# A change to a kernel

A Trainium2 kernel in raw Bass. Each change is traced through the code before it is run; then its result is given, and at the end why.

## The inputs

From the reference program:

~~~python
D_MODEL = 1024
BATCH = 1
SEQ = 256
DEPTH = 2
N_MIXERS = 3
CHUNK = 64
D_FF = 2816
LN_EPS = 1e-5
NORM_EPS = 1e-6
DN_ALPHA = (2 * DEPTH) ** 0.25
DN_BETA = (8 * DEPTH) ** -0.25
GLA_HEADS = 4
GLA_DK = D_MODEL // (2 * GLA_HEADS)
GLA_DV = D_MODEL // GLA_HEADS
GLA_KEY = GLA_HEADS * GLA_DK
GLA_VAL = GLA_HEADS * GLA_DV
GLA_RANK = 16
GLA_TAU = 16.0
GLA_SPLITS = (GLA_KEY, GLA_KEY, GLA_VAL, GLA_VAL, GLA_RANK)
RET_HEADS = 4
RET_DK = D_MODEL // RET_HEADS
RET_DV = 2 * D_MODEL // RET_HEADS
RET_KEY = RET_HEADS * RET_DK
RET_VAL = RET_HEADS * RET_DV
RET_SPLITS = (RET_KEY, RET_KEY, RET_VAL, RET_VAL)
ROPE_BASE = 10000.0
SSD_INNER = 2 * D_MODEL
SSD_HEADDIM = 64
SSD_HEADS = SSD_INNER // SSD_HEADDIM
SSD_GROUPS = 4
SSD_HPG = SSD_HEADS // SSD_GROUPS
SSD_STATE = 128
SSD_CONV = 4
SSD_CONV_DIM = SSD_INNER + 2 * SSD_GROUPS * SSD_STATE
SSD_SPLITS = (SSD_INNER, SSD_CONV_DIM, SSD_HEADS)
N_LAYERS_A = len(range(0, DEPTH, N_MIXERS))
DEPTH_2 = 1
HEAD_DIM = 64
def setup_inputs(seed=0):
    out = dict(first_inputs(seed))
    for name, value in second_inputs(seed + 1).items():
        if name != "x":
            out[name + "_2"] = value
    return out
def setup_inputs(seed=0):
    import zlib
    import numpy as np
    out = dict(_drawn_inputs(seed))
    spreads = {}
    factors = {'gla_b_gate': 5.616,
     'gla_norm_g': 8.0,
     'ret_norm_g': 24.624,
     'b_forget_2': 64.0,
     'ln1_b_2': 2.925,
     'ln2_b_2': 2.869}
    for name, (base, spread) in spreads.items():
        noise = np.random.default_rng([zlib.crc32(name.encode()), seed]).standard_normal(out[name].shape)
        drawn = base * np.exp(spread * noise) if base else spread * noise
        out[name] = __import__('jax').numpy.asarray(drawn.astype(out[name].dtype))
    for name, factor in factors.items():
        out[name] = (out[name] * factor).astype(out[name].dtype)
    return out
~~~

## The kernel

This version passes the check below. Parts that the changes do not touch are left out, as marked.

~~~python
from contextlib import ExitStack
import concourse.bass as bass
import numpy as np
from concourse import mybir
F32 = mybir.dt.float32
F32R = mybir.dt.float32r
U32 = mybir.dt.uint32
ALU = mybir.AluOpType
ACT = mybir.ActivationFunctionType
AX_X = mybir.AxisListType.X
P = 128
D = 1024
TOK = 256
TB = TOK // P
KC = D // P
NCOL = 512
TILE = 2048
POOL_COLS = 1024
RING = 3
# ... lines 20 to 22 left out
GLA_HEADS, GLA_DK, GLA_DV, GLA_RANK, GLA_TAU = 4, 128, 256, 16, 16.0
CHUNK = 64
RET_HEADS, RET_DK, RET_DV = 4, 256, 512
HEADS, HEAD_DIM = 8, 64
IDX_HEADS = 16
# ... lines 28 to 37 left out
GLA_UNITS, RET_UNITS, SEC_UNITS = 6, 12, 11
N_FFN0 = 0
N_GLA = N_FFN0 + FFN_TILES
N_GLA_OUT = N_GLA + 2 * GLA_UNITS
# ... lines 42 to 52 left out
def build(nc, io):
    ctx = ExitStack()
    with ctx:
        def sb(name, shape, dt=F32, where=ctx):
            return where.enter_context(nc.sbuf_tensor(name, shape, dt))
        def sem(name):
            return ctx.enter_context(nc.semaphore(name))
# ... lines 60 to 66 left out
        rstd = sb("rstd", [P, 8])
        minus_half = sb("minus_half", [P, 8])
        g_bg = sb("gla_b_gate", [P, GLA_HEADS])
# ... lines 70 to 75 left out
        x_hi, x_lo = x_both[:, :, 0, :], x_both[:, :, 1, :]
# ... lines 77 to 80 left out
        ident, tri, later_of, ones = (cst[:, i, :] for i in range(4))
        squares = sb("squares", [P, D])
        bank = ctx.enter_context(nc.psum_tensor("psum", [P, 8, NCOL], F32))
        acc = bank[:, 0:4, :]
# ... lines 85 to 93 left out
        with ExitStack() as ph:
            g_qT = sb("gla_qT", [P, GLA_HEADS, TOK], F32, ph)
            g_kT = sb("gla_kT", [P, GLA_HEADS, TOK], F32, ph)
            g_v = sb("gla_v", [P, TB, D], F32, ph)
            g_r = sb("gla_r", [P, TB, D], F32, ph)
            g_z = sb("gla_z", [P, GLA_HEADS, TOK], F32, ph)
# ... lines 100 to 103 left out
            g_end = sb("gla_exp_to_end", [P, GLA_HEADS, TOK], F32, ph)
            g_kend = sb("gla_k_end", [P, TB, GLA_HEADS * GLA_DK], F32, ph)
            g_s = sb("gla_scores", [P, TB, GLA_HEADS, P], F32, ph)
            g_state = sb("gla_state", [P, 3, GLA_HEADS, GLA_DV], F32, ph)
# ... lines 108 to 115 stand in the diff
            chunk_keep = g_cst[:, 0:TOK]
            chunk_mask = g_cst[:, TOK:TOK + GLA_HEADS * P]
# ... lines 118 to 131 left out
        with ExitStack() as ph:
# ... lines 133 to 141 left out
                a_qi = sb("att_qiT", [P, 8, TOK], F32, sub)
            a_oh = sb("att_out_hi", [P, 12, TOK], F32R, ph)
# ... lines 144 to 151 stand in the diff
            a_sc = sb("att_score", [P, 2, CAUSAL], F32, ph)
            a_top = sb("att_top8", [P, 8], F32, ph)
            a_max = sb("att_max", [P, 2, TB, HEADS], F32, ph)
            a_sum = sb("att_sum", [P, TB, HEADS], F32, ph)
# ... lines 156 to 166 left out
        pair_free = [sem("pair_free0"), sem("pair_free1")]
# ... lines 168 to 171 left out
        var_ready, rstd_ready = sem("var_ready"), sem("rstd_ready")
        xn_ready, resid_ready = sem("xn_ready"), sem("resid_ready")
        rows_loaded = sem("rows_loaded")
        turned, turned_hi, operand_ready = sem("turned"), sem("turned_hi"), sem("operand_ready")
# ... lines 176 to 178 left out
        dve_step, pool_step, act_step = sem("dve_step"), sem("pool_step"), sem("act_step")
        out_stored = sem("out_stored")
        gla_loaded, ret_loaded, att_loaded = sem("gla_loaded"), sem("ret_loaded"), sem("att_loaded")
        low_ready, low_copied, z_ready = sem("low_ready"), sem("low_copied"), sem("z_ready")
# ... lines 183 to 186 left out
        upd_ready, state_ready, gla_o = sem("upd_ready"), sem("state_ready"), sem("gla_o")
        ss_ready, gate_ready, mixed = sem("ss_ready"), sem("gate_ready"), sem("mixed")
# ... lines 189 to 191 left out
        unit_copied = sem("unit_copied")
        small_ready, small_copied = sem("small_ready"), sem("small_copied")
        small_turned, wf_copied, ki_doubled = sem("small_turned"), sem("wf_copied"), sem("ki_doubled")
# ... lines 195 to 200 stand in the diff
        p_turned, pt_act, pt_dve = sem("p_turned"), sem("pt_act"), sem("pt_dve")
# ... lines 202 to 205 left out
        pairs = [work[:, 0:2, :], work[:, 2:4, :]]
        quarter_pair = [pairs[0], pairs[0], pairs[1], pairs[0]]
        ret_hi = lambda c: r_hi2[:, c:c + 2, :] if c < KC else x_hi[:, c - KC:c - KC + 2, :]
        block_acc = lambda tb: acc[:, 2 * tb:2 * tb + 2, :]
# ... lines 210 to 217 left out
        turns, at = {"x": 0}, KC // 2
# ... lines 219 to 222 left out
        groups = ((1, range(0, 4)), (1, range(4, 8)), (0, range(8)))
# ... lines 224 to 332 left out
        def _(act):
# ... lines 334 to 415 left out
            def unit(n, u, out, func=ACT.Copy, scale=1.0):
                split_hi(n + 3)
                act.wait_ge(weights_used, n + 2)
                src = pairs[u % 2]
                ins = nc.scalar.activation(out, src, func, scale=scale)
                ins.then_inc(pair_free[u % 2], 1)
                split_hi(n + 4)
            act.dma_start(ident, io["constants"][:, 0, :]).then_inc(ident_loaded, 16)
# ... lines 424 to 432 left out
            act.dma_start(g_gain[:, :], io["gla_gain"]).then_inc(gla_loaded, 16)
            layer_norm(1, N_GLA)
            n = N_GLA
            act.wait_ge(gla_loaded, 16 * 5)
# ... lines 437 to 443 stand in the diff
            link(nc.scalar.activation(g_t[:, :, :], g_t[:, :, :], ACT.Exp))
            nc.scalar.activation(g_t[:, :, :], g_t[:, :, :], ACT.Ln, bias=1.0).then_inc(ln1p_ready, 1)
            unit(n + 4, 2, as_pair(g_qT[:, :, :]), scale=GLA_DK ** -0.5)
            act.wait_ge(cum_ready, 1)
            nc.scalar.activation(g_up[:, :, :], g_cum[:, :, :], ACT.Exp, scale=1.0 / GLA_TAU)
            nc.scalar.activation(g_dn[:, :, :], g_cum[:, :, :], ACT.Exp, scale=-1.0 / GLA_TAU)
            nc.scalar.activation(g_end[:, :, :], g_end[:, :, :], ACT.Exp, scale=1.0 / GLA_TAU).then_inc(exp_ready, 1)
            unit(n + 6, 3, as_pair(g_kT[:, :, :]))
            split_hi(n + 11)
# ... lines 453 to 466 stand in the diff
            def square_sums(tb):
                for h in range(GLA_HEADS):
                    act.wait_ge(gla_o, 2 * tb + h // 2 + 1)
                    src = acc[:, 2 * tb + h // 2, (h % 2) * GLA_DV:(h % 2 + 1) * GLA_DV]
                    link(nc.scalar.activation(g_junk[:, :], src, ACT.Square,
                                              accum_out=g_ss[:, 4 * tb + h:4 * tb + h + 1]))
                act.sem_inc(var_ready, 1)
            act.wait_ge(weights_used, n + 10)
            nc.scalar.activation(g_r[:, :, 0:512], pairs[0], ACT.Silu).then_inc(pair_free[0], 1)
            gate_copied(4)
# ... lines 477 to 489 stand in the diff
            ffn(N_FFN1, 1)
# ... lines 491 to 502 left out
            act.dma_start(r_gain, io["ret_gain"].to_broadcast([P, RET_DV])).then_inc(ret_loaded, 16)
# ... lines 504 to 506 left out
            def quarter_hi(h):
                for b in range(2):
                    act.wait_ge(turned, turns["ret"] + 2 * h + b + 1)
                    nc.scalar.activation(ret_hi(4 * h + 2 * b), two(quarter_pair[h][:, b, :]), ACT.Copy).then_inc(turned_hi, 1)
# ... lines 511 to 529 left out
            act.dma_start(a_bf[:, :], io["b_forget"].to_broadcast([P, HEADS])).then_inc(att_loaded, 16)
            layer_norm(6, N_SEC)
            n = N_SEC
            def part(u, out, scale=1.0, mid=None):
                split_hi(n + 2 * u + 3)
                if mid:
                    mid()
                act.wait_ge(weights_used, n + 2 * u + 2)
                nc.scalar.activation(out, pairs[u % 2], ACT.Copy, scale=scale).then_inc(pair_free[u % 2], 1)
# ... lines 539 to 543 left out
                                     acc[:, 2 * (p % 2):2 * (p % 2) + 2, :], ACT.Relu).then_inc(relu_done, 1)
# ... lines 545 to 551 stand in the diff
                for h in heads:
                    ins = nc.scalar.activation(a_p[:, h, block_cols(tb)], a_p[:, h, block_cols(tb)], ACT.Exp,
                                               bias=a_max[:, 1, tb, h:h + 1], accum_out=a_sum[:, tb, h:h + 1])
                ins.then_inc(exp_done, 1)
            def pt_copy(br, heads):
                for h in heads:
                    act.wait_ge(p_turned, 8 * br + h + 1)
                    nc.scalar.activation(a_pt[:, h, :], acc[:, h % 4, 0:CAUSAL], ACT.Copy).then_inc(pt_act, 1)
            def out_hi(br):
                act.wait_ge(o_ready, br + 1)
                nc.scalar.activation(as_pair(a_oh[:, 4 * br:4 * br + 4, :]), acc[:, 0:2, :], ACT.Copy).then_inc(o_hi_done, 1)
            def stick_ln(r):
                rows = slice(4 * r, 4 * r + 4)
# ... lines 565 to 567 left out
                nc.scalar.activation(a_pt[:, rows, :], a_pt[:, rows, :], ACT.Ln, bias=1.0).then_inc(sb_ln, 1)
            def stick_exp(r):
                rows = slice(4 * r, 4 * r + 4)
                act.wait_ge(sb_t, r + 1)
                nc.scalar.activation(a_p[:, rows, :], a_p[:, rows, :], ACT.Exp).then_inc(sb_exp, 1)
            def gate(j):
# ... lines 574 to 578 left out
                ins = nc.scalar.activation(sig_of(half, b), pairs[u % 2], ACT.Sigmoid)
                ins.then_inc(pair_free[u % 2], 1)
# ... lines 581 to 586 stand in the diff
            act.wait_ge(small_ready, 1)
            rows = HEAD_DIM + IDX_HEADS + HEADS
            nc.scalar.activation(a_ki[0:rows, :], acc[0:rows, 0, 0:TOK], ACT.Copy).then_inc(small_copied, 1)
            def copy_small():
                act.wait_ge(small_turned, 1)
                nc.scalar.activation(a_wf[:, :, :], acc[:, 1, 0:64].rearrange("p (t c) -> p t c", t=TB)[:, :, 0:24],
                                     ACT.Copy).then_inc(wf_copied, 1)
                act.dma_start(a_ki[HEAD_DIM:2 * HEAD_DIM, :], a_ki[0:HEAD_DIM, :]).then_inc(ki_doubled, 16)
# ... lines 595 to 598 left out
            nc.scalar.activation(a_lf[:, 1], a_lf[:, 1], ACT.Ln, bias=1.0).then_inc(lf_ln, 1)
# ... lines 600 to 690 left out
        def _(dve):
            step = [0]
            def mark(ins):
                step[0] += 1
                ins.then_inc(dve_step, 1)
                return step[0]
            def link(ins):
                dve.wait_ge(dve_step, mark(ins))
            def split_lo(n, i=0):
                if n >= N_TILES:
                    return
                s = slot_of(n)
                dve.wait_ge(hi_split, i * RING + (n + 1))
                nc.vector.tensor_tensor(w_lo[:, s, :], raw[:, s, :], w_hi[:, s, :].bitcast(F32),
                                        ALU.subtract).then_inc(lo_split, 1)
# ... lines 706 to 823 left out
            def tail_lo(lo, whole, hi, count):
                dve.wait_ge(tail_hi_done, count)
                nc.vector.tensor_tensor(lo[:, :, :], whole[:, :, :], hi[:, :, :].bitcast(F32), ALU.subtract).then_inc(tail_ready, 1)
# ... lines 827 to 830 left out
            link(nc.vector.memset(g_s[:, :, :, :], 0.0))
# ... lines 832 to 839 stand in the diff
            split_lo(n + 6)
            dve.wait_ge(ln1p_ready, 1)
            link(nc.vector.scalar_tensor_tensor(out=g_z[:, :, :], in0=g_z[:, :, :], scalar=0.0, in1=g_t[:, :, :],
                                                op0=ALU.min, op1=ALU.subtract))
# ... lines 844 to 847 left out
            nc.vector.tensor_tensor(g_end[:, :, :].rearrange("p h (c t) -> p (h c) t", t=CHUNK),
                                    cum_c[:, :, CHUNK - 1:CHUNK].to_broadcast([P, 16, CHUNK]), cum_c,
                                    ALU.subtract).then_inc(cum_ready, 1)
# ... lines 851 to 857 left out
            nc.vector.tensor_tensor(g_dn[:, :, :], g_kT[:, :, :], g_dn[:, :, :], ALU.mult).then_inc(dec_ready, 1)
            split_lo(n + 10)
            split_lo(n + 11)
            for tb in range(TB):
# ... lines 862 to 871 stand in the diff
                dve.wait_ge(state_ready, c)
                for h in range(GLA_HEADS):
                    end = c * CHUNK + CHUNK - 1
                    last = nc.vector.scalar_tensor_tensor(out=g_state[:, c, h, :], in0=g_state[:, c - 1, h, :],
# ... lines 876 to 909 stand in the diff
            ffn(N_FFN1, 1)
# ... lines 911 to 917 left out
            for u in range(4):
# ... lines 919 to 921 left out
                for j in range(2):
                    if u:
                        dve.wait_ge(rope_done, 2 * (u - 1) + j + 1)
                    src = pairs[(u + 1) % 2][:, j, :].rearrange("p (b t) -> p b t", b=2)
# ... lines 926 to 1071 left out
            def stick_mask(r):
                dve.wait_ge(sb_exp, r + 1)
                rows = slice(4 * r, 4 * r + 4)
                nc.vector.tensor_tensor(a_p[:, rows, :], a_p[:, rows, :], strict4, ALU.mult).then_inc(sb_a, 1)
            def gate_product(j):
# ... lines 1077 to 1083 left out
                dve.sem_inc(pair_free[u % 2], 1)
# ... lines 1085 to 1092 left out
            link(nc.vector.tensor_tensor(a_lf[:, 0], a_wf[:, :, IDX_HEADS:],
                                         a_bf[:, :].rearrange("p (t h) -> p t h", t=1).to_broadcast([P, TB, HEADS]), ALU.add))
            nc.vector.scalar_tensor_tensor(out=a_lf[:, 1], in0=a_lf[:, 0], scalar=-1.0, in1=a_lf[:, 0],
# ... lines 1096 to 1103 stand in the diff
            split_lo(n + 8)
            index_scores(2)
            split_lo(n + 9)
            index_scores(3)
            index_scores(4)
# ... lines 1109 to 1114 stand in the diff
            pick_largest(1, 4)
            split_lo(n + 13)
# ... lines 1117 to 1222 left out
        def _(pe):
# ... lines 1224 to 1232 left out
            def turn_rows(what, src, tb, banks, ready, value):
                def turn_bank(b):
                    pe.wait_ge(ready, value(b))
                    for j in range(4):
                        c = 4 * b + j
                        ins = nc.tensor.transpose(banks[:, b, j * P:(j + 1) * P], src[:, tb, c * P:(c + 1) * P], ident)
                    ins.then_inc(turned, 1)
                return (lambda: turn_bank(0)), (lambda: turn_bank(1))
# ... lines 1241 to 1279 left out
            def tokens_unit(n, out, i=0, between={}):
                for s in range(2):
                    slot = slot_of(n + s)
                    pe.wait_ge(lo_split, i + (n + s + 1))
                    for k in range(4):
                        c = 4 * s + k
                        if c in between:
                            between[c]()
                        cols = slice(k * NCOL, (k + 1) * NCOL)
                        for tb in range(TB):
                            t = slice(tb * P, (tb + 1) * P)
                            last = three(out[:, tb, :], x_hi[:, c, t], x_lo[:, c, t], w_hi[:, slot, cols], w_lo[:, slot, cols],
                                         c == 0, c == KC - 1)
                    last.then_inc(weights_used, 1)
# ... lines 1294 to 1334 left out
            def down(n, h_hi, h_lo, chunks, first, final, i=0, ready=None):
                slot = slot_of(n)
                pe.wait_ge(lo_split, i + (n + 1))
                for k, c in enumerate(chunks):
                    if ready is not None:
                        pe.wait_ge(operand_ready, ready + c // 2 + 1)
                    for tb in range(TB):
                        t = slice(tb * P, (tb + 1) * P)
                        for half in range(2):
                            cols = slice(k * D + half * NCOL, k * D + (half + 1) * NCOL)
# ... lines 1345 to 1351 stand in the diff
                    for s in range(tiles):
                        slot = slot_of(n + s)
                        pe.wait_ge(lo_split, n + s + 1)
                        pe.wait_ge(ready, value(tb, s))
                        order = [(k, half) for k in range(2) for half in range(2)]
                        if final is not None and s == tiles - 1:
                            order.sort(key=lambda at: at[1])
# ... lines 1359 to 1366 stand in the diff
                            last = three(acc[:, 2 * tb + half, :], h_hi[:, c, t], h_lo[:, c, t], w_hi[:, slot, cols],
                                         w_lo[:, slot, cols], first and s == 0 and k == 0,
                                         final is not None and s == tiles - 1 and k == 1, inner)
                            if final is not None and s == tiles - 1 and k == 1 and (tb, half) != (1, 1):
                                last.then_inc(acc_ready, 1)
                        if tb == TB - 1:
                            last.then_inc(weights_used, 1)
            def turn_hidden(j, cols, banks):
                pe.wait_ge(hid_done, j + 1)
                src = hid[:, :, :].rearrange("p c t -> p (c t)")
                for c in range(cols // P):
                    for tb in range(TB):
                        at = (c % 2) * TOK + tb * P
                        ins = nc.tensor.transpose(banks[:, c // 2, at:at + P], src[:, tb * cols + c * P:tb * cols + (c + 1) * P], ident)
                ins.then_inc(hid_turned, 1)
            def hidden_chunks(slots, each):
                return [(hid_hi, hid_lo, each * s + k) for s in slots for k in range(each)]
            def ffn(n0, f):
# ... lines 1385 to 1408 left out
                block_product(n0 + FFN_TILES - 3, hid_ready, lambda tb, s: j0 + FFN_STEPS - 2 + s, hidden_chunks((2, 0, 1), 2),
                              final=(1, 3, 4, 6)[f])
# ... lines 1411 to 1420 left out
            for c in range(KC):
                last = three(acc[:, 0, 0:TOK], g_tail_hi[:, c, :], g_tail_lo[:, c, :], x_hi[:, c, :], x_lo[:, c, :],
                             c == 0, c == KC - 1)
            last.then_inc(low_ready, 1)
# ... lines 1425 to 1432 stand in the diff
                for tb in range(TB):
                    for h in range(GLA_HEADS):
                        last = nc.tensor.transpose(acc[:, 3 * tb, h * P:(h + 1) * P], g_end[:, h, tb * P:(tb + 1) * P], ident)
                    last.then_inc(kend_turned, 1)
                for tb in range(TB):
                    t = slice(tb * P, (tb + 1) * P)
                    for h in range(GLA_HEADS):
# ... lines 1440 to 1491 stand in the diff
            normed_unit(N_FFN2, pairs[0], 3)
# ... lines 1493 to 1503 left out
            def head_outputs(tb):
                if tb == 0:
                    pe.wait_ge(rs_decayed, RET_HEADS)
                    pe.wait_ge(pair_free[1], 3 + 4)
                else:
                    pe.wait_ge(ret_normed, 1)
                for h in range(RET_HEADS):
                    for kb in range(tb + 1):
                        cols = slice(tb * P, (tb + 1) * P) if kb == 0 else slice(TOK, CAUSAL)
                        last = mm(acc[:, h, :], r_s[:, h, cols], r_v[:, kb, h * RET_DV:(h + 1) * RET_DV],
# ... lines 1514 to 1520 stand in the diff
                        ins = nc.tensor.transpose(quarter_pair[h][:, c // 2, at:at + P],
                                                  r_o[:, tb, (4 * h + c) * P:(4 * h + c + 1) * P], ident)
                    if c % 2:
                        ins.then_inc(turned, 1)
            def first_quarter():
                pe.wait_ge(pair_free[0], 9)
                turn_quarter(0)
            between = {8: {4: lambda: head_outputs(0)}, 11: {4: first_quarter}}
            for u in range(1, RET_UNITS):
                if u >= 2:
                    pe.wait_ge(pair_free[u % 2], 3 + u // 2)
# ... lines 1532 to 1569 left out
            def turn_small():
                pe.wait_ge(small_copied, 1)
                rows = slice(HEAD_DIM, HEAD_DIM + IDX_HEADS + HEADS)
# ... lines 1573 to 1575 left out
            def dots(p):
                if p >= 2:
                    pe.wait_ge(relu_done, p - 1)
                tb, first = dot_passes[p]
                pe.wait_ge(pair_free[1 if first < 8 else 0], pair_count(1 if first < 8 else 2))
                width = TOK if tb else P
                for i in range(NCOL // width):
                    for b in range(2):
                        h = first + 2 * i + b
                        rows = slice(HEAD_DIM * b, HEAD_DIM * (b + 1))
                        last = mm(acc[:, 2 * (p % 2) + b, i * width:(i + 1) * width], a_qi[rows, h // 2, tb * P:(tb + 1) * P],
                                  a_ki[rows, 0:width], start=(i == 0), stop=True, skip_group_check=True)
                last.then_inc(dots_ready, 1)
            def forget_sums():
# ... lines 1590 to 1609 stand in the diff
                for h in heads:
                    b, i = h % 2, (h - heads[0]) // 2
                    rows = slice(HEAD_DIM * b, HEAD_DIM * (b + 1))
# ... lines 1613 to 1616 left out
            def turn_p(br, heads):
                pe.wait_ge(p_ready, 3 * br + 3)
                for h in heads:
# ... lines 1620 to 1623 left out
                    nc.tensor.transpose(acc[:, h % 4, TOK:CAUSAL], a_p[:, h, TOK:CAUSAL], ident).then_inc(p_turned, 1)
# ... lines 1625 to 1676 left out
            def turn_merged(half):
                pe.wait_ge(merged_ready, half + 1)
                for c in range(4 * half, 4 * half + 4):
                    for tb in range(TB):
                        at = (c % 2) * TOK + tb * P
                        ins = nc.tensor.transpose(work[:, (c // 2 + 2) % 4, at:at + P], merged[:, tb, c * P:(c + 1) * P], ident)
                    if c % 2:
                        ins.then_inc(turned, 1)
# ... lines 1685 to 1690 left out
            unit(3, features_unit, between={1: lambda: dots(2), 3: lambda: dots(3), 5: lambda: dots(4)})
# ... lines 1692 to 1698 stand in the diff
                pe.wait_ge(max_ready, 1)
# ... lines 1700 to 1767 left out
def _weight_stream(a):
# ... lines 1769 to 1797 left out
    tiles += down[-2:]
# ... lines 1799 to 1804 stand in the diff
    square = np.stack([np.eye(P), i[:, None] <= i[None, :], i[:, None] > i[None, :], np.ones((P, P))], 1).astype(f)
    t = np.arange(TOK)
    keep = np.broadcast_to(t % CHUNK != 0, (P, TOK))
    same = (i[:, None] // CHUNK == i[None, :] // CHUNK) & (i[:, None] <= i[None, :])
    gla = np.concatenate([keep] + [same] * GLA_HEADS, 1).astype(f)
# ... lines 1810 to 1819 left out
    before = np.concatenate([i[:, None] < t[None, :], i[:, None] < i[None, :]], 1)
    att = np.stack([np.where(gap >= 0, 0.0, NEG), -gap, before], 1).astype(f)
    return square, gla, ret, att
def kernel(**inputs):
# ... lines 1824 to 1827 left out
    square, gla, ret, att = _constants()
# ... lines 1829 to 1831 left out
    arrays = {
        "weights": weights,
        "x": a["x"][0].reshape(TB, P, D),
# ... lines 1835 to 1841 stand in the diff
        "ret_constants": ret,
# ... lines 1843 to 1849 left out
    for name, v in arrays.items():
        data[f"in_{name}"] = np.ascontiguousarray(v)
        io[name] = nc.dram_tensor(f"in_{name}", v.shape, F32, kind="ExternalInput").ap()
    io["out"] = nc.dram_tensor("out_0", (TB, P, D), F32, kind="ExternalOutput").ap()
# ... lines 1854 to 1856 left out
~~~

## The check

Each version is built for the chip and then run in the instruction-level simulator with its race detector on. The run must end, and the outputs must be finite and agree with the reference within bounds. A version can fail by a data race, a semaphore race, a deadlock, NaN or inf, wrong values, a read of memory that it has not written, or a refusal by the build. The simulator fills memory that was never written with NaN and refuses most reads of bytes that still belong to an earlier tile.

## Change 1, to the kernel above

~~~diff
--- before.py
+++ after.py
@@ -108,8 +108,8 @@
             g_tail = sb("gla_w_low", [P, KC, P], F32, ph)
             g_tail_hi = sb("gla_w_low_hi", [P, KC, P], F32R, ph)
             g_tail_lo = sb("gla_w_low_lo", [P, KC, P], F32R, ph)
-            g_low = sb("gla_low", [GLA_RANK, TOK], F32, ph)
-            g_wg = sb("gla_w_gate", [GLA_RANK, GLA_HEADS * GLA_DK], F32, ph)
+            g_low = sb("gla_low", [P, TOK], F32, ph)
+            g_wg = sb("gla_w_gate", [P, GLA_DK], F32, ph)
             g_gain = sb("gla_gain", [P, 2], F32, ph)
             g_cst = sb("gla_constants", [P, TOK + GLA_HEADS * P], F32, ph)
             g_junk = sb("gla_junk", [P, GLA_DV], F32, ph)
@@ -144,8 +144,10 @@
             a_ol = sb("att_out_lo", [P, 12, TOK], F32R, ph)
             a_ki = sb("att_kiT", [P, TOK], F32, ph)
             a_wf = sb("att_wi_fg", [P, TB, IDX_HEADS + HEADS], F32, ph)
-            a_lf = sb("att_log_f", [P, 3, TB, HEADS], F32, ph)
-            a_cT = sb("att_minus_cT", [HEADS, TOK], F32, ph)
+            a_lf = sb("att_log_f", [P, 2, TB, HEADS], F32, ph)
+            a_lfs = sb("att_log_f_repeated", [P, TB, HEAD_DIM + HEADS], F32, ph)
+            a_cT = sb("att_minus_cT", [HEAD_DIM + HEADS, 2, TOK], F32R, ph)
+            a_pick = sb("att_pick", [P, P], F32R, ph)
             a_c = sb("att_c", [P, TB, HEADS], F32, ph)
             a_cst = sb("att_constants", [P, 3, CAUSAL], F32, ph)
             a_bf = sb("att_b_forget", [P, HEADS], F32, ph)
@@ -195,6 +197,7 @@
         tail_hi_done, tail_ready = sem("tail_hi_done"), sem("tail_ready")
         dots_ready, relu_done, dots_used = sem("dots_ready"), sem("relu_done"), sem("dots_used")
         lf_exp, lf_ln, lf_ready, cum_f, cT_copied = sem("lf_exp"), sem("lf_ln"), sem("lf_ready"), sem("cum_f"), sem("cT_copied")
+        pick_copied, cT_split = sem("pick_copied"), sem("cT_split")
         lf_in = sem("lf_in")
         logits_ready, max_ready, exp_done = sem("logits_ready"), sem("max_ready"), sem("exp_done")
         weight_ready, p_ready = sem("weight_ready"), sem("p_ready")
@@ -437,7 +440,7 @@
             nc.scalar.activation(g_tail_hi[:, :, :], g_tail[:, :, :], ACT.Copy).then_inc(tail_hi_done, 1)
             unit(n, 0, g_v[:, :, 0:512])
             act.wait_ge(low_ready, 1)
-            nc.scalar.activation(g_low[:, :], acc[0:GLA_RANK, 0, 0:TOK], ACT.Copy).then_inc(low_copied, 1)
+            nc.scalar.activation(g_low[:, :], acc[:, 0, 0:TOK], ACT.Copy).then_inc(low_copied, 1)
             flat = lambda t: t.rearrange("p h t -> p (h t)")
             unit(n + 2, 1, g_v[:, :, 512:1024])
             act.wait_ge(naz_ready, 1)
@@ -453,14 +456,13 @@
             for tb in range(TB):
                 act.wait_ge(kend_turned, tb + 1)
                 nc.scalar.activation(g_kend[:, tb, :], acc[:, 3 * tb, :], ACT.Copy).then_inc(kend_copied, 1)
-            def gained_hi(tb, banks):
-                for b in range(2):
-                    act.wait_ge(turned, turns["gla"] + 2 * tb + b + 1)
-                    for half in range(2):
-                        last = nc.scalar.activation(x_hi[:, 4 * b + half:4 * b + 4:2, tb * P:(tb + 1) * P],
-                                                    banks[:, b, :].rearrange("p (c t) -> p c t", c=4)[:, half::2, :],
-                                                    ACT.Copy, scale=g_gain[:, half:half + 1])
-                    last.then_inc(turned_hi, 1)
+            def gained_hi(tb, b):
+                act.wait_ge(turned, turns["gla"] + 2 * b + tb + 1)
+                for half in range(2):
+                    last = nc.scalar.activation(x_hi[:, 4 * b + half:4 * b + 4:2, tb * P:(tb + 1) * P],
+                                                pairs[b][:, tb, :].rearrange("p (c t) -> p c t", c=4)[:, half::2, :],
+                                                ACT.Copy, scale=g_gain[:, half:half + 1])
+                last.then_inc(turned_hi, 1)
             def gate_copied(u):
                 act.wait_ge(pair_free[u % 2], u // 2 + 1)
                 act.sem_inc(unit_copied, 1)
@@ -477,13 +479,15 @@
             split_hi(n + 12)
             split_hi(n + 13)
             square_sums(0)
+            square_sums(1)
+            gained_hi(0, 0)
             act.wait_ge(weights_used, n + 12)
             nc.scalar.activation(g_r[:, :, 512:1024], pairs[1], ACT.Silu).then_inc(pair_free[1], 1)
             gate_copied(5)
+            gained_hi(1, 0)
             split_hi(n + 14)
-            gained_hi(0, pairs[1])
-            square_sums(1)
-            gained_hi(1, pairs[0])
+            for tb in range(TB):
+                gained_hi(tb, 1)
             for j in range(2):
                 split_hi(N_GLA_OUT + j + 3)
             layer_norm(2, N_FFN1)
@@ -545,7 +549,7 @@
             def copy_sums():
                 act.wait_ge(cum_f, 1)
                 nc.scalar.activation(a_c[:, :, :], acc[:, 1, 0:TB * HEADS].rearrange("p (t h) -> p t h", t=TB), ACT.Copy)
-                nc.scalar.activation(a_cT[:, :], acc[0:HEADS, 0, 0:TOK], ACT.Copy, scale=-1.0).then_inc(cT_copied, 1)
+                nc.scalar.activation(a_cT[:, 0, :], acc[0:HEAD_DIM + HEADS, 0, 0:TOK], ACT.Copy, scale=-1.0).then_inc(cT_copied, 1)
             def softmax_exp(br, g):
                 tb, heads = groups[g]
                 act.wait_ge(max_ready, 3 * br + g + 1)
@@ -581,6 +585,7 @@
                 act.wait_ge(pair_free[u % 2], pair_count(u))
                 act.sem_inc(sig_done, 1)
             act.wait_ge(att_loaded, 48)
+            nc.scalar.activation(a_pick[:, :], ident, ACT.Copy).then_inc(pick_copied, 1)
             nc.scalar.activation(a_tail_hi[:, :, :], a_tail[:, :, :], ACT.Copy).then_inc(tail_hi_done, 1)
             part(0, a_v[:, 0])
             split_hi(n + 4)
@@ -832,8 +837,7 @@
             split_lo(n + 5)
             dve.wait_ge(z_ready, 1)
             for h in range(GLA_HEADS):
-                last = nc.vector.tensor_scalar(g_z[:, h, :], acc[:, 1 + h // 2, (h % 2) * TOK:(h % 2 + 1) * TOK],
-                                               g_bg[:, h:h + 1], None, ALU.add)
+                last = nc.vector.tensor_scalar(g_z[:, h, :], acc[:, h, 0:TOK], g_bg[:, h:h + 1], None, ALU.add)
             link(last)
             nc.vector.scalar_tensor_tensor(out=g_t[:, :, :], in0=g_z[:, :, :], scalar=-1.0, in1=g_z[:, :, :],
                                            op0=ALU.mult, op1=ALU.min).then_inc(naz_ready, 1)
@@ -862,10 +866,9 @@
                 dve.wait_ge(gs_ready, tb + 1)
                 nc.vector.copy_predicated(g_s[:, tb].rearrange("p h i -> p (h i)"), chunk_mask.bitcast(U32),
                                           acc[:, 1 + tb, :]).then_inc(gs_masked, 1)
-            split_lo(n + 12)
             def state(c):
                 dve.wait_ge(upd_ready, c + 1)
-                src = (block_acc(1) if c == 0 else pairs[0]).rearrange("p a (b v) -> p (a b) v", b=2)
+                src = (block_acc(1), block_acc(0), pairs[0])[c].rearrange("p a (b v) -> p (a b) v", b=2)
                 if c == 0:
                     nc.vector.tensor_copy(g_state[:, 0], src).then_inc(state_ready, 1)
                     return
@@ -876,34 +879,39 @@
                                                           scalar=g_up[:, h, end:end + 1], in1=src[:, h, :],
                                                           op0=ALU.mult, op1=ALU.add)
                 last.then_inc(state_ready, 1)
-            def gated_output(tb):
-                count[0] += 1
-                dve.wait_ge(rstd_ready, count[0])
-                dve.wait_ge(unit_copied, 2)
-                for h in range(GLA_HEADS):
+            def gated_output(tb, half):
+                if half == 0:
+                    count[0] += 1
+                    dve.wait_ge(rstd_ready, count[0])
+                dve.wait_ge(unit_copied, half + 1)
+                for h in range(2 * half, 2 * half + 2):
                     cols = slice(h * GLA_DV, (h + 1) * GLA_DV)
                     last = nc.vector.scalar_tensor_tensor(
                         out=g_v[:, tb, cols], in0=acc[:, 2 * tb + h // 2, (h % 2) * GLA_DV:(h % 2 + 1) * GLA_DV],
                         scalar=rstd[:, 4 * tb + h:4 * tb + h + 1], in1=g_r[:, tb, cols], op0=ALU.mult, op1=ALU.mult)
                 last.then_inc(mixed, 1)
-            def gained_lo(tb, banks):
-                for b in range(2):
-                    dve.wait_ge(turned_hi, turns["gla"] + 2 * tb + b + 1)
-                    for half in range(2):
-                        part = lambda t: t[:, 4 * b + half:4 * b + 4:2, tb * P:(tb + 1) * P]
-                        last = nc.vector.scalar_tensor_tensor(
-                            out=part(x_lo), in0=banks[:, b, :].rearrange("p (c t) -> p c t", c=4)[:, half::2, :],
-                            scalar=g_gain[:, half:half + 1], in1=part(x_hi).bitcast(F32), op0=ALU.mult, op1=ALU.subtract)
-                    last.then_inc(operand_ready, 1)
+            def gained_lo(tb, b):
+                dve.wait_ge(turned_hi, turns["gla"] + 2 * b + tb + 1)
+                for half in range(2):
+                    part = lambda t: t[:, 4 * b + half:4 * b + 4:2, tb * P:(tb + 1) * P]
+                    last = nc.vector.scalar_tensor_tensor(
+                        out=part(x_lo), in0=pairs[b][:, tb, :].rearrange("p (c t) -> p c t", c=4)[:, half::2, :],
+                        scalar=g_gain[:, half:half + 1], in1=part(x_hi).bitcast(F32), op0=ALU.mult, op1=ALU.subtract)
+                last.then_inc(operand_ready, 1)
             state(0)
+            state(1)
+            split_lo(n + 12)
             split_lo(n + 13)
-            state(1)
-            gated_output(0)
             state(2)
-            gained_lo(0, pairs[1])
+            gated_output(0, 0)
+            gained_lo(0, 0)
+            gated_output(1, 0)
+            for tb in range(TB):
+                gated_output(tb, 1)
+            gained_lo(1, 0)
             split_lo(n + 14)
-            gated_output(1)
-            gained_lo(1, pairs[0])
+            for tb in range(TB):
+                gained_lo(tb, 1)
             for j in range(2):
                 split_lo(N_GLA_OUT + j + 3)
             layer_norm(2, N_FFN1, 1.0)
@@ -1096,8 +1104,12 @@
                                            op0=ALU.mult, op1=ALU.min).then_inc(lf_in, 1)
             split_lo(n + 6)
             dve.wait_ge(lf_ln, 1)
-            nc.vector.scalar_tensor_tensor(out=a_lf[:, 2], in0=a_lf[:, 0], scalar=0.0, in1=a_lf[:, 1],
-                                           op0=ALU.min, op1=ALU.subtract).then_inc(lf_ready, 1)
+            repeated = lambda t: t.rearrange("p (r h) -> p r h", r=1).to_broadcast([P, HEAD_DIM // HEADS + 1, HEADS])
+            for tb in range(TB):
+                last = nc.vector.scalar_tensor_tensor(
+                    out=a_lfs[:, tb, :].rearrange("p (r h) -> p r h", h=HEADS), in0=repeated(a_lf[:, 0, tb, :]),
+                    scalar=0.0, in1=repeated(a_lf[:, 1, tb, :]), op0=ALU.min, op1=ALU.subtract)
+            last.then_inc(lf_ready, 1)
             split_lo(n + 7)
             index_scores(0)
             index_scores(1)
@@ -1109,6 +1121,9 @@
             split_lo(n + 10)
             index_scores(5)
             link(nc.vector.tensor_tensor(a_sc[:, 0, :], a_sc[:, 0, :], causal, ALU.add))
+            dve.wait_ge(cT_copied, 1)
+            nc.vector.scalar_tensor_tensor(out=a_cT[:, 1, :], in0=acc[0:HEAD_DIM + HEADS, 0, 0:TOK], scalar=-1.0,
+                                           in1=a_cT[:, 0, :].bitcast(F32), op0=ALU.mult, op1=ALU.subtract).then_inc(cT_split, 1)
             split_lo(n + 11)
             pick_largest(1, 4)
             split_lo(n + 12)
@@ -1345,7 +1360,7 @@
                             last = three(acc[:, 2 * tb + half, :], h_hi[:, c, t], h_lo[:, c, t], w_hi[:, slot, cols],
                                          w_lo[:, slot, cols], first and k == 0, final and k == len(chunks) - 1)
                 last.then_inc(weights_used, 1)
-            def block_product(n, ready, value, chunks, first=False, final=None, between=None):
+            def block_product(n, ready, value, chunks, first=False, final=None, hooks={}):
                 tiles = len(chunks) // 2
                 for tb in range(TB):
                     t = slice(tb * P, (tb + 1) * P)
@@ -1359,8 +1374,8 @@
                         for k, half in order:
                             h_hi, h_lo, c = chunks[2 * s + k]
                             inner = (None, None)
-                            if between and (tb, s, k, half) == (0, 1, 1, 0):
-                                inner = between
+                            if (tb, s, k, half) in hooks:
+                                hooks[tb, s, k, half]()
                             if final is not None and final < 8 and (tb, s, k, half) == ((1, 1, 1, 1) if tiles == 2 else (1, 2, 0, 0)):
                                 inner = turn_normed(final, 0)
                             cols = slice(k * D + half * NCOL, k * D + (half + 1) * NCOL)
@@ -1425,8 +1440,8 @@
             def gate_logits():
                 pe.wait_ge(low_copied, 1)
                 for h in range(GLA_HEADS):
-                    last = mm(acc[:, 1 + h // 2, (h % 2) * TOK:(h % 2 + 1) * TOK], g_wg[:, h * GLA_DK:(h + 1) * GLA_DK],
-                              g_low[:, :], start=(h % 2 == 0), stop=True, skip_group_check=True)
+                    rows = slice(32 * h, 32 * h + GLA_RANK)
+                    last = mm(acc[:, h, 0:TOK], g_wg[rows, :], g_low[rows, :], start=True, stop=True, skip_group_check=True)
                 last.then_inc(z_ready, 1)
             def chunk_scores():
                 pe.wait_ge(dec_ready, 1)
@@ -1440,52 +1455,62 @@
                         last = mm(acc[:, 1 + tb, h * P:(h + 1) * P], g_dn[:, h, t], g_qT[:, h, t],
                                   start=(h == 0), stop=True, skip_group_check=True)
                     last.then_inc(gs_ready, 1)
-            def update(c, out):
-                rows, tb = slice((c % 2) * CHUNK, (c % 2 + 1) * CHUNK), c // 2
+            def update(*chunks):
                 for h in range(GLA_HEADS):
-                    last = mm(out[:, h // 2, (h % 2) * GLA_DV:(h % 2 + 1) * GLA_DV],
-                              g_kend[rows, tb, h * GLA_DK:(h + 1) * GLA_DK], g_v[rows, tb, h * GLA_DV:(h + 1) * GLA_DV],
-                              start=(h % 2 == 0), stop=True, skip_group_check=True)
-                last.then_inc(upd_ready, 1)
+                    for c, out in chunks:
+                        rows, tb = slice((c % 2) * CHUNK, (c % 2 + 1) * CHUNK), c // 2
+                        last = mm(out[:, h // 2, (h % 2) * GLA_DV:(h % 2 + 1) * GLA_DV],
+                                  g_kend[rows, tb, h * GLA_DK:(h + 1) * GLA_DK], g_v[rows, tb, h * GLA_DV:(h + 1) * GLA_DV],
+                                  start=(h % 2 == 0), stop=True, skip_group_check=True)
+                        if h == GLA_HEADS - 1:
+                            last.then_inc(upd_ready, 1)
             def gla_out(tb, h):
                 return acc[:, 2 * tb + h // 2, (h % 2) * GLA_DV:(h % 2 + 1) * GLA_DV]
             def within_chunks(tb):
                 for h in range(GLA_HEADS):
                     mm(gla_out(tb, h), g_s[:, tb, h, :], g_v[:, tb, h * GLA_DV:(h + 1) * GLA_DV],
                        start=(h % 2 == 0), stop=False, skip_group_check=True)
-            def from_state(c):
-                rows, tb = slice((c % 2) * CHUNK, (c % 2 + 1) * CHUNK), c // 2
-                pe.wait_ge(state_ready, c)
+            def from_state(*chunks):
                 for h in range(GLA_HEADS):
-                    last = mm(gla_out(tb, h)[rows], g_qT[:, h, c * CHUNK:(c + 1) * CHUNK], g_state[:, c - 1, h, :],
-                              start=False, stop=True, skip_group_check=True)
-                    if c % 2 and h % 2:
-                        last.then_inc(gla_o, 1)
-            def second_chunk():
-                pe.wait_ge(state_ready, 1)
+                    for c in chunks:
+                        rows, tb = slice((c % 2) * CHUNK, (c % 2 + 1) * CHUNK), c // 2
+                        last = mm(gla_out(tb, h)[rows], g_qT[:, h, c * CHUNK:(c + 1) * CHUNK], g_state[:, c - 1, h, :],
+                                  start=False, stop=True, skip_group_check=True)
+                        if c % 2 and h % 2:
+                            last.then_inc(gla_o, 1)
+            def first_three_chunks():
+                pe.wait_ge(state_ready, 2)
+                for tb in range(TB):
+                    within_chunks(tb)
+                from_state(1, 2)
                 pe.wait_ge(pair_free[0], 3)
-                update(1, pairs[0])
-                from_state(1)
-                within_chunks(1)
+                update((2, pairs[0]))
+            def turn_gated(tb, half):
+                pe.wait_ge(mixed, 2 * half + tb + 1)
+                for j in range(4):
+                    c = 4 * half + j
+                    ins = nc.tensor.transpose(pairs[half][:, tb, j * P:(j + 1) * P], g_v[:, tb, c * P:(c + 1) * P], ident)
+                ins.then_inc(turned, 1)
+            def last_chunk():
+                pe.wait_ge(state_ready, 3)
+                from_state(3)
+                turn_gated(0, 0)
+            def turn_second_half():
+                pe.wait_ge(pair_free[1], 3)
+                for tb in range(TB):
+                    turn_gated(tb, 1)
             tokens_unit(n + 2, pairs[1], between={4: gate_logits})
             for u, between in ((2, {}), (3, {}), (4, {4: chunk_scores})):
                 pe.wait_ge(pair_free[u % 2], u // 2)
                 (features_unit if u < 4 else tokens_unit)(n + 2 * u, pairs[u % 2], between=between)
             pe.wait_ge(kend_copied, TB)
             pe.wait_ge(gs_masked, TB)
-            update(0, block_acc(1))
-            within_chunks(0)
+            update((0, block_acc(1)), (1, block_acc(0)))
             pe.wait_ge(pair_free[1], 2)
-            tokens_unit(n + 10, pairs[1], between={4: second_chunk})
-            pe.wait_ge(state_ready, 2)
-            update(2, pairs[0])
-            from_state(2)
-            for turn_bank in turn_rows("gla", g_v, 0, pairs[1], mixed, lambda b: 1):
-                turn_bank()
-            from_state(3)
-            block_product(N_GLA_OUT, operand_ready, lambda tb, s: turns["gla"] + 2 * tb + 1, [(x_hi, x_lo, c) for c in range(4)],
-                         first=True, between=turn_rows("gla", g_v, 1, pairs[0], mixed, lambda b: 2))
-            block_product(N_GLA_OUT + 2, operand_ready, lambda tb, s: turns["gla"] + 2 * tb + 2,
+            tokens_unit(n + 10, pairs[1], between={4: first_three_chunks, 6: last_chunk})
+            block_product(N_GLA_OUT, operand_ready, lambda tb, s: turns["gla"] + tb + 1, [(x_hi, x_lo, c) for c in range(4)],
+                         first=True, hooks={(0, 0, 1, 0): lambda: turn_gated(1, 0), (0, 1, 1, 0): turn_second_half})
+            block_product(N_GLA_OUT + 2, operand_ready, lambda tb, s: turns["gla"] + 2 + tb + 1,
                          [(x_hi, x_lo, c) for c in range(4, 8)], final=2)
             normed_unit(N_FFN1, pairs[0], 2)
             ffn(N_FFN1, 1)
@@ -1514,7 +1539,7 @@
                                   start=(kb == 0), stop=(kb == tb))
                 last.then_inc(ret_o, 1)
             def turn_quarter(h):
-                pe.wait_ge(mixed, TB + h + 1)
+                pe.wait_ge(mixed, 2 * TB + h + 1)
                 for c in range(4):
                     for tb in range(TB):
                         at = (c % 2) * TOK + tb * P
@@ -1590,20 +1615,24 @@
                 pe.wait_ge(lf_ready, 1)
                 pe.wait_ge(consts_loaded, 16)
                 pe.wait_ge(relu_done, 5)
-                mm(acc[:, 1, 0:HEADS], tri, a_lf[:, 2, 0, :], start=True, stop=True, skip_group_check=True)
-                mm(acc[:, 1, HEADS:2 * HEADS], ones, a_lf[:, 2, 0, :], start=False, stop=False, skip_group_check=True)
-                mm(acc[:, 1, HEADS:2 * HEADS], tri, a_lf[:, 2, 1, :], start=False, stop=True, skip_group_check=True)
-                mm(acc[0:HEADS, 0, 0:P], a_lf[:, 2, 0, :], tri, start=True, stop=True, skip_group_check=True)
-                mm(acc[0:HEADS, 0, P:TOK], a_lf[:, 2, 0, :], ones, start=False, stop=False, skip_group_check=True)
-                mm(acc[0:HEADS, 0, P:TOK], a_lf[:, 2, 1, :], tri, start=False, stop=True, skip_group_check=True).then_inc(cum_f, 1)
+                mm(acc[:, 1, 0:HEADS], tri, a_lfs[:, 0, 0:HEADS], start=True, stop=True, skip_group_check=True)
+                mm(acc[:, 1, HEADS:2 * HEADS], ones, a_lfs[:, 0, 0:HEADS], start=False, stop=False, skip_group_check=True)
+                mm(acc[:, 1, HEADS:2 * HEADS], tri, a_lfs[:, 1, 0:HEADS], start=False, stop=True, skip_group_check=True)
+                by_head = acc[0:HEAD_DIM + HEADS, 0, :]
+                mm(by_head[:, 0:P], a_lfs[:, 0, :], tri, start=True, stop=True, skip_group_check=True)
+                mm(by_head[:, P:TOK], a_lfs[:, 0, :], ones, start=False, stop=False, skip_group_check=True)
+                mm(by_head[:, P:TOK], a_lfs[:, 1, :], tri, start=False, stop=True, skip_group_check=True).then_inc(cum_f, 1)
             def key_sums(g):
                 tb, heads = groups[g]
                 width = TOK if tb else P
-                for h in heads:
-                    b, i = h % 2, (h - heads[0]) // 2
-                    mm(acc[:, 2 * ((g + 1) % 2) + b, i * width:(i + 1) * width],
-                       ident[0:HEADS, h:h + 1].to_broadcast([HEADS, P]), a_cT[:, 0:width],
-                       start=(i == 0), stop=False, skip_group_check=True)
+                for i in range(len(heads) // 2):
+                    for part in range(2):
+                        for b in range(2):
+                            rows = slice(HEAD_DIM * b, HEAD_DIM * b + HEADS)
+                            h = HEAD_DIM * b + heads[0] + 2 * i + b
+                            mm(acc[:, 2 * ((g + 1) % 2) + b, i * width:(i + 1) * width],
+                               a_pick[rows, h:h + 1].to_broadcast([HEADS, P]), a_cT[rows, part, 0:width],
+                               start=(i == 0 and part == 0), stop=False, skip_group_check=True)
             def logits(br, g):
                 tb, heads = groups[g]
                 width = TOK if tb else P
@@ -1692,7 +1721,8 @@
             unit(4, features_unit, between={1: lambda: dots(5), 4: forget_sums})
             unit(5, features_unit)
             def first_logits():
-                pe.wait_ge(cT_copied, 1)
+                pe.wait_ge(pick_copied, 1)
+                pe.wait_ge(cT_split, 1)
                 pe.wait_ge(relu_done, 6)
                 logits(0, 0)
             def third_logits():
@@ -1799,6 +1829,11 @@
     small = [w[:, at["ki"]:at["ki"] + HEAD_DIM], w[:, at["wi"]:at["wi"] + IDX_HEADS], w[:, at["fg"]:at["fg"] + HEADS]]
     small = np.concatenate(small + [np.zeros((D, P - HEAD_DIM - IDX_HEADS - HEADS), np.float32)], 1)
     return np.stack(tiles), small
+def _row_groups(w):
+    groups = np.zeros((P, GLA_DK), np.float32)
+    for h in range(GLA_HEADS):
+        groups[32 * h:32 * h + GLA_RANK] = w[:, h * GLA_DK:(h + 1) * GLA_DK]
+    return groups
 def _constants():
     f = np.float32
     i = np.arange(P)
@@ -1835,7 +1870,7 @@
         "constants": square,
         "ln_rows": np.stack([r for g, b in zip(gains, shifts) for r in (g, b)]),
         "gla_w_low": by_chunk(np.concatenate([a["gla_w_in"][0][:, 3 * D:]] * (P // GLA_RANK), 1)),
-        "gla_w_gate": a["gla_w_gate"][0],
+        "gla_w_gate": _row_groups(a["gla_w_gate"][0]),
         "gla_b_gate": a["gla_b_gate"][0].reshape(GLA_HEADS, P).T,
         "gla_constants": gla,
         "gla_gain": a["gla_norm_g"][0].reshape(2, P).T,
~~~

### Trace

1. Diff, hunk by hunk.
- `g_low` becomes [P, TOK] and `g_wg` becomes [P, 128].
- `a_lf` shrinks to 2 planes. `a_lfs` and `a_pick` are new. `a_cT` is now [72, 2, TOK] in F32R.
- Semaphores `pick_copied` and `cT_split` are added.
- ACT copies all 128 rows of acc bank 0 into `g_low`.
- `gained_hi(tb, b)` now reads `pairs[b][:, tb, :]`.
- ACT order becomes squares 0, squares 1, gained (0,0), Silu of unit 5, gained (1,0), `split_hi(n + 14)`, gained (0,1) and (1,1).
- `copy_sums` writes 72 rows, and `a_pick` is copied from `ident`.
- DVE reads z from banks 0..3. `state` takes its source per chunk. `gated_output` and `gained_lo` are split by half.
- DVE writes `a_lfs` and the low part of `a_cT`.
- PE: `block_product` gets hooks. `gate_logits` uses row groups. `update` and `from_state` interleave chunks. The transposes move.
- `turn_quarter` waits for `2 * TB + h + 1`.
- `forget_sums`, `key_sums` and `first_logits` change, and the host gets `_row_groups`.

2. Gate logits. Head h uses rows 32h..32h+15 of `g_wg` and `g_low`. The host repeats the 16 low-rank columns 8 times, so each 16-row group of bank 0 holds them, and `_row_groups` fills 32h..32h+15. Does writing bank 0 hit the read of `low`? `pe.wait_ge(low_copied, 1)` closes that. The four row tiles write four different banks, which meets the Trainium skill's PSUM rule on row tiles. DVE reads `acc[:, h, 0:TOK]` after `z_ready`, and the next writers of banks 0 and 3 wait for `dec_ready`, which DVE gives later.

3. First updates. PE waits for `kend_copied` 2 (banks 0, 3 read) and `gs_masked` 2 (banks 1, 2 read). Chunk 0 goes to banks 2, 3 and chunk 1 to banks 0, 1. Row tiles 0 and 64 always meet in different banks. `upd_ready` reaches 1 then 2 at h=3. DVE `state(0)` reads banks 2, 3 at 1, while PE has only chunk 1's bank 1 left. `state(1)` waits for 2 and `state_ready` 1. No overlap here.

4. `first_three_chunks` at c=4 of unit n+10. It waits for `state_ready` 2, so banks 0..3 are all read. `within_chunks(0)` starts banks 0, 1 and `within_chunks(1)` starts 2, 3. Then `from_state(1, 2)` adds with start=False onto set bits. `gla_o` becomes 1 at h=1 (bank 0 complete) and 2 at h=3 (bank 1 complete). Chunk 2 goes to `pairs[0]` after `pair_free[0]` 3, and `upd_ready` is 3.

5. Is there a cycle? DVE passes `split_lo(n + 12)` and `split_lo(n + 13)`. Their high halves come from ACT before `square_sums(0)`, and the second needs tile n+10 used, which happens before c=4. Then `state(2)` gives `state_ready` 3. PE at c=6 runs `from_state(3)`, `gla_o` 3 and 4. ACT finishes both `square_sums`. `gated_output(0, 0)` needs `unit_copied` 1, given by `gate_copied(4)`. `mixed` becomes 1 and `turn_gated(0, 0)` proceeds. The chain moves.

6. Does `gained_hi(0, 0)` overwrite `x_hi` while the unit still reads it? It writes chunks 0..3, tokens 0..127. The transposes raise `turned` at c=6, after the matmuls of c=0..3, and PE completes matmuls in program order. Chunks 6 and 7 remain, and they are untouched.

7. What protects the acc banks when the output product starts? After gating is split by half, DVE runs:
- `gated_output(0, 0)`: h=0,1, reads acc bank 0, `mixed` 1.
- `gained_lo(0, 0)`: `operand_ready` base+1.
- `gated_output(1, 0)`: bank 2, `mixed` 2.
- `gated_output(0, 1)`: h=2,3, `in0=acc[:, 2 * tb + h // 2, ...]` = acc bank 1, after `dve.wait_ge(unit_copied, half + 1)` = 2.

PE, after c=7 of unit n+10, enters `block_product(N_GLA_OUT, ...)` with tb=0, s=0. The waits are `lo_split` n+13, already given by `split_lo(n + 12)`, and `pe.wait_ge(ready, value(tb, s))` with `turns["gla"] + tb + 1` = base+1. That value is met by `gained_lo(0, 0)` alone.

8. The order list is (0,0), (0,1), (1,0), (1,1), since `final` is None. The first product writes `acc[:, 0, :]`, whose gating read is done. The second, k=0 half=1, writes `acc[:, 1, :]` with `first and s == 0 and k == 0` true, so it restarts bank 1. The hook (0,0,1,0) comes only after it, and waits just for `mixed` 2.

9. Can some other wait cover DVE's read of bank 1? That read needs `unit_copied` 2, which ACT gives in `gate_copied(5)` after `weights_used` n+12 and the whole Silu of `pairs[1]`. PE raises `weights_used` n+12 with the last matmul of c=7 and goes straight on. No PE wait between that and the write of bank 1 names `mixed` 3, `unit_copied`, or `pair_free[1]` 3. The last of these stands only in `turn_second_half` at (0,1,1,0). `operand_ready` base+1 precedes `gated_output(0, 1)` in DVE's own order. The removed `gated_output(0)` read all four heads before `gained_lo`, which was the old cover. So PE's write and DVE's read of acc bank 1 are unordered, and in practice the write comes first and destroys heads 2 and 3 of tokens 0..127.

10. For tb=1 the wait is base+2, raised by `gained_lo(1, 0)`, which stands after both `gated_output(tb, 1)`. Banks 2 and 3 are safe. The fault is confined to bank 1.

11. `mixed` totals: four gated increments, so `2 * TB + h + 1` in `turn_quarter` is consistent.

12. Forget sums. Column 64+k of `a_lfs` is head k, because 9 repeats of 8 give 72 columns. `key_sums` picks column 64b+head of `a_pick`, an identity copy. Start holds only at i=0, part=0, and part 1 accumulates. Row tiles 0 and 64 use banks b=0 and b=1. `cT_split` orders the low part before `first_logits`. ACT's read of `ident` follows many `turned` waits on PE transposes that use it. The place of `copy_sums` on ACT is left out, so a stall at DVE's new `cT_copied` wait cannot be judged.

13. Space in the attention phase grows by about 2 KiB per partition, and the total cannot be formed.

14. Weighing: the bank 1 conflict is on every schedule, because nothing orders the two accesses, and it comes in the first layer, before the attention changes. Wrong values would also follow, but the race detector should meet the unordered PSUM access first. The forecast is a data race on acc bank 1 between PE's first output product and DVE's `gated_output(0, 1)`.

Verdict before the run: it fails with a data race (chance of passing: 4 in 100).

### Result

The version failed with a data race.

~~~text
PsumBankConflict: PSUM bank conflict (core 0): DVE READ(psum) and the earlier PE WRITE(psum) both use PSUM bank 1, partitions 0-31, and nothing orders them: the earlier instruction is PE instruction #1509 and engine DVE is only synchronized with PE instructions through #1487.
Prior Instruction I-5159 :  PE Matmult out=[dt.float32@psum_set+512:[[4096, 128], [1, 512]]] in=[dt.float32r@weights_hi_set+2560:[[6144, 128], [1, 512]], dt.float32r@operand_set+1280:[[4096, 128], [1, 128]]] start_tensor_calc=False stop_tensor_calc=False tile_size=(128, 128) tile_position=(0, 0) 
Current Instruction I-2189 : DVE TensorScalarPtr wait:S[unit_copied]>=2 out=[dt.float32@gla_v_set+512:[[2048, 128], [1, 256]]] in=[dt.float32@psum_set+512:[[4096, 128], [1, 256]], dt.float32@rstd_set+2:[[8, 128], [1, 1]], dt.float32@gla_r_set+512:[[2048, 128], [1, 256]]] op0=AluOpType.mult reverse0=False op1=AluOpType.mult reverse1=False apply_transpose=False is_tensor_scalar_addr=False is_scalar_tensor_tensor=True is_tensor_tensor_scan=False negate_second_output=False 
~~~

## Trying a fix

Steps 7 to 9 found it. PSUM bank 1 is `psum_set+512`; DVE's read with `S[unit_copied]>=2` is `gated_output(0, 1)`; PE #1509, operand offset 1280, is chunk 2, half 1, at (0, 1, 0, 1). PE's first bank 1 write must wait for `mixed` 3.

~~~diff
--- before.py
+++ after.py
@@ -1510,5 +1510,6 @@
             tokens_unit(n + 10, pairs[1], between={4: first_three_chunks, 6: last_chunk})
             block_product(N_GLA_OUT, operand_ready, lambda tb, s: turns["gla"] + tb + 1, [(x_hi, x_lo, c) for c in range(4)],
-                         first=True, hooks={(0, 0, 1, 0): lambda: turn_gated(1, 0), (0, 1, 1, 0): turn_second_half})
+                         first=True, hooks={(0, 0, 0, 1): lambda: pe.wait_ge(mixed, 3), (0, 0, 1, 0): lambda: turn_gated(1, 0),
+                                            (0, 1, 1, 0): turn_second_half})
             block_product(N_GLA_OUT + 2, operand_ready, lambda tb, s: turns["gla"] + 2 + tb + 1,
                          [(x_hi, x_lo, c) for c in range(4, 8)], final=2)
~~~

The hook stands before the product that restarts bank 1, so every later write there follows DVE's third `mixed` increment. No cycle arises: `gated_output(0, 1)` needs the Silu of unit 5, released by `weights_used` n+12, and no transpose of the later hooks. Banks 2 and 3 already wait for `operand_ready` base+2. The remaining risk is a hidden fault in the attention sums, whose surroundings are partly left out. Chance of passing: 86 in 100.

The patched version passed the check.

The run confirms that the wait for `mixed` 3 orders PE's bank 1 writes behind `gated_output(0, 1)`, and nothing behind it fails; the patched version was not run on a chip. The patch cures the fault and keeps the change. It gives up an overlap: `turn_gated(1, 0)`, which needs `mixed` 2, now stands behind `mixed` 3. Taking both half 0 products first, with the wait after that hook, would keep it.

## Why change 1 failed

The deciding rule, from the message and the Trainium skill's PSUM page, is that two engines on one bank and quadrant need an ordering. In the version before the change, `gated_output(0)` read all four heads before `gained_lo`.

A chip would be harmed too: besides a possible collision error, the start=True product can overwrite heads 2 and 3 of tokens 0 to 127 before they are gated (not run).

The trace in hindsight. The forecast was right. Step 9 decided it, on the bank 1 write found in step 8. The message names a later write to that bank than the one in step 8, and both were uncovered. Step 12 left the place of `copy_sums` open because its lines are left out, and its remark on `ident` rests on an assumed run of earlier waits. The patched version keeps the change's attention code, its `cT_copied` wait and its buffers, and it passed, so that doubt and the space doubt of step 13 are settled for the simulator and the build.

To carry over. When a PSUM-draining step is split so that part of it moves behind the semaphore that releases the next matmul group, list each bank still to be read after that increment. Compare them with the banks which the released group writes before a wait that follows those reads; a wait for anything else in between does not cover them.
